# A change to a kernel

A Trainium2 kernel in Tile. Each change is traced through the code before it is run; then its result is given, and at the end why.

## The inputs

From the reference program:

~~~python
D_MODEL = 1024
BATCH = 1
SEQ = 512
DEPTH = 2
CTX_LEN = 256
GRID_W = 64
EPS = 1e-6
ROPE_BASE = 10000.0
Q_BLOCK = 128
f32 = jnp.float32
H_A = 4
DH_A = 64
DV_A = 2 * DH_A
A_W = H_A * DV_A
H_B = 4
DH_B = 128
B_W = H_B * DH_B
GDN_CHUNK = 64
CONV_K = 5
H_C = 8
DH_C = 128
WIN_R = 8
WIN_C = 16
MIX_ODD = H_C * DH_C
MIX_EVEN = A_W + B_W
EVEN_IN = 3 * A_W + 4 * B_W + 4 * H_B
EVEN_CUTS = [A_W, 2 * A_W, 3 * A_W, 3 * A_W + 3 * B_W, 3 * A_W + 4 * B_W]
FF_HIDDEN = ((8 * D_MODEL // 3 + 255) // 256) * 256
N_EVEN = (DEPTH + 1) // 2
N_ODD = DEPTH // 2
kernel_name = "hybrid_diffattn_gdn_natten_trunk"
_drawn_inputs = setup_inputs
def setup_inputs(seed: int = 0) -> dict:
    key = jax.random.key(seed)
    ks = jax.random.split(key, 24)
    d = D_MODEL
    nrm = lambda k, shape, s: jax.random.normal(k, shape, f32) * s
    dt = jnp.exp(jax.random.uniform(ks[17], (N_EVEN, 2, H_B), f32, math.log(1e-3), math.log(1e-1)))
    return {
        "x": nrm(ks[0], (BATCH, SEQ, d), 1.0),
        "c": nrm(ks[1], (BATCH, d), 1.0),
        "ctx": nrm(ks[2], (BATCH, CTX_LEN, d), 1.0),
        "c_ctx": nrm(ks[3], (d,), 1.0),
        "ada_w": nrm(ks[4], (DEPTH, d, 6 * d), 0.5 * d ** -0.5),
        "ada_b": nrm(ks[5], (DEPTH, 6 * d), 0.01),
        "norm_mix": 1.0 + nrm(ks[6], (DEPTH, d), 0.02),
        "norm_ffn": 1.0 + nrm(ks[7], (DEPTH, d), 0.02),
        "ffn_w_in": nrm(ks[8], (DEPTH, d, 2 * FF_HIDDEN), d ** -0.5),
        "ffn_w_out": nrm(ks[9], (DEPTH, FF_HIDDEN, d), FF_HIDDEN ** -0.5),
        "even_w_in": nrm(ks[10], (N_EVEN, d, EVEN_IN), d ** -0.5),
        "even_w_out": nrm(ks[11], (N_EVEN, MIX_EVEN, d), MIX_EVEN ** -0.5),
        "diff_qk_gain": 1.0 + nrm(ks[12], (N_EVEN, 2, DH_A), 0.02),
        "diff_lambda": nrm(ks[13], (N_EVEN, 4, DH_A), 0.1),
        "diff_subln": 1.0 + nrm(ks[14], (N_EVEN, DV_A), 0.02),
        "gdn_conv": nrm(ks[15], (N_EVEN, CONV_K, 3 * B_W), CONV_K ** -0.5),
        "gdn_a_log": jnp.log(jax.random.uniform(ks[16], (N_EVEN, 2, H_B), f32, 1.0, 16.0)),
        "gdn_dt_bias": dt + jnp.log(-jnp.expm1(-dt)),
        "gdn_norm": 1.0 + nrm(ks[18], (N_EVEN, DH_B), 0.02),
        "odd_w_in": nrm(ks[19], (N_ODD, d, 3 * MIX_ODD), d ** -0.5),
        "odd_w_out": nrm(ks[20], (N_ODD, MIX_ODD, d), MIX_ODD ** -0.5),
        "na_qk_gain": 1.0 + nrm(ks[21], (N_ODD, 2, DH_C), 0.02),
        "na_rpb": nrm(ks[22], (N_ODD, H_C, 2 * WIN_R - 1, 2 * WIN_C - 1), 0.02),
    }
def setup_inputs(seed=0):
    import zlib
    import numpy as np
    out = dict(_drawn_inputs(seed))
    spreads = {}
    factors = {'ada_b': 3.51,
     'norm_mix': 8.0,
     'norm_ffn': 6.656,
     'diff_qk_gain': 8.0,
     'diff_lambda': 8.0,
     'diff_subln': 58.067,
     'gdn_norm': 8.0,
     'na_qk_gain': 8.0,
     'na_rpb': 200.0}
    for name, (base, spread) in spreads.items():
        noise = np.random.default_rng([zlib.crc32(name.encode()), seed]).standard_normal(out[name].shape)
        drawn = base * np.exp(spread * noise) if base else spread * noise
        out[name] = __import__('jax').numpy.asarray(drawn.astype(out[name].dtype))
    for name, factor in factors.items():
        out[name] = (out[name] * factor).astype(out[name].dtype)
    return out
~~~

## The kernel

This version passes the check below. Parts that the changes do not touch are left out, as marked.

~~~python
import math
from contextlib import ExitStack
import concourse.bass as bass
import concourse.tile as tile
from concourse import mybir
F32 = mybir.dt.float32
F32R = mybir.dt.float32r
I32 = mybir.dt.int32
AF = mybir.ActivationFunctionType
ALU = mybir.AluOpType
AX = mybir.AxisListType
PSUM = bass.MemoryType.PSUM
D = 1024
NC_TOK = 256
NL_TOK = 512
NT = NC_TOK + NL_TOK
KT = 8
EPS = 1e-6
# ... lines 19 to 21 left out
LAT = slice(256, 768)
# ... lines 23 to 26 left out
def const_layout():
# ... lines 28 to 30 left out
    def add(name, a):
        a = np.ascontiguousarray(a, np.float32).reshape(128, -1)
        o = sum(x.shape[1] for x in parts)
        CONST_W[name] = (o, a.shape[1])
        parts.append(a)
# ... lines 36 to 50 left out
    col = (t % 64).astype(np.float32)
# ... lines 52 to 54 left out
    return np.concatenate(parts, axis=1)
# ... lines 56 to 58 left out
LAB = [""]
def lab(name):
    LAB[0] = name
    MARK(name)
# ... lines 63 to 70 left out
        self.done = set()
    def add(self, gen, prio, name=None, after=(), cls=0):
        self.s.append([gen, prio, self.t, name, set(after), name or "", cls])
# ... lines 74 to 97 left out
def build(tc, a, out, dbg=None):
    nc = tc.nc
    V, G, S, T, DMA = nc.vector, nc.gpsimd, nc.scalar, nc.tensor, nc.sync
    es = ExitStack()
    with es:
        cp = es.enter_context(tc.tile_pool(name="cp", bufs=1))
        hp = es.enter_context(tc.tile_pool(name="hp", bufs=1))
        wp = es.enter_context(tc.tile_pool(name="wp", bufs=4))
# ... lines 106 to 108 left out
        DMA.dma_start(out=cst, in_=a["cst"])
        def cc(name):
            o, n = CONST_W[name]
            return cst[:, o:o + n]
        ident, ones = cc("ident"), cc("le")[:, 127:128]
# ... lines 114 to 121 left out
            st = wp.tile([128, n], F32, name="st", tag="st", bufs=2)
# ... lines 123 to 127 left out
            hi = wp.tile([128, n], F32R, name="whi", tag="whi", bufs=3)
# ... lines 129 to 134 left out
        def mm3(ps, pairs, pace=0):
# ... lines 136 to 147 left out
        def rsqrt(pool, v, n, tag="rs"):
            y = pool.tile([128, n], F32, name="rs_y", tag=tag + "y")
            t = pool.tile([128, n], F32, name="rs_t", tag=tag + "t")
            vh = pool.tile([128, n], F32, name="rs_v", tag=tag + "v")
            V.tensor_scalar(out=y.bitcast(I32), in0=v.bitcast(I32), scalar1=1, scalar2=None, op0=ALU.logical_shift_right)
            V.tensor_scalar(out=y.bitcast(I32), in0=y.bitcast(I32), scalar1=-1.0, scalar2=float(0x5F375A86), op0=ALU.mult, op1=ALU.add)
            V.tensor_scalar(out=vh, in0=v, scalar1=-0.5, scalar2=None, op0=ALU.mult)
            for _ in range(3):
                V.tensor_tensor(out=t, in0=y, in1=y, op=ALU.mult)
                V.tensor_tensor(out=t, in0=t, in1=vh, op=ALU.mult)
                V.scalar_tensor_tensor(out=y, in0=t, scalar=1.5, in1=y, op0=ALU.add, op1=ALU.mult)
            return y
        scT = ct("scT", [128, KT, 32])
        V.memset(scT, 0.0)
        S.activation(out=scT[:, :, 0:2], in_=cvec, func=AF.Silu)
# ... lines 163 to 211 left out
        def norm_mod(x, av, sv, pool, psp, mk, lat_only=False, perm=False):
# ... lines 213 to 217 left out
            for k in range(KT):
                sq = ssq if k == 0 else pool.tile([128, NT], F32, name="sq", tag="sq", bufs=2)
# ... lines 220 to 226 left out
            t0 = tts[0]
# ... lines 228 to 238 left out
            for k in range(KT):
                t = pool.tile([128, NT], F32, name="nt", tag="nt", bufs=2)
                for s, sl in segs:
# ... lines 242 to 248 left out
                    V.scalar_tensor_tensor(
                        out=lo[k][:, sl], in0=t[:, sl], scalar=sv[s][:, k:k + 1], in1=hi[k][:, sl].bitcast(F32),
                        op0=ALU.add, op1=ALU.subtract,
                    )
            return hi, lo
        env = dict(locals())
        import types
        kx = types.SimpleNamespace(**env)
        dr = es.enter_context(tc.tile_pool(name="dr", bufs=1, space=bass.MemoryType.DRAM))
        kx.mixd = [dr.tile([128, NT], F32, name=f"mixd{i}", tag=f"mixd{i}") for i in range(4)]
        kx.mixa = [dr.tile([128, NT], F32, name=f"mixa{i}", tag=f"mixa{i}") for i in range(4)]
        kx.qkvd = [[dr.tile([128, 772], F32, name=f"qkvd{i}{z}", tag=f"qkvd{i}{z}") for z in range(3)] for i in range(4)]
        kx.x1d = [dr.tile([128, NT], F32, name=f"x1d{c}", tag=f"x1d{c}") for c in range(KT)]
        kx.rawd = [dr.tile([128, 6, 256], F32, name=f"rawd{i}", tag=f"rawd{i}") for i in range(6)]
        kx.sgd = [dr.tile([128, NT], F32, name=f"sgd{i}", tag=f"sgd{i}") for i in range(4)]
        with tc.tile_pool(name="x0", bufs=1) as x0p, tc.tile_pool(name="x0s", bufs=2, space=PSUM) as x0s:
            x = []
            for k in range(KT):
                t = x0p.tile([128, NT], F32, name=f"x0_{k}", tag=f"x0_{k}")
                DMA.dma_start(out=t, in_=a["xT"][:, k, :])
                x.append(t)
            def stage0(src, n):
                st = x0p.tile([128, n], F32, name="st0", tag="st0", bufs=12)
                if src is not None:
                    DMA.dma_start(out=st, in_=src)
# ... lines 274 to 278 left out
        if dbg == "h0":
            for k in range(KT):
                t = cp.tile([128, 512], F32, name="dbg", tag="dbg")
                V.tensor_tensor(out=t, in0=hi[k][:, LAT].bitcast(F32), in1=lo[k][:, LAT].bitcast(F32), op=ALU.add)
                DMA.dma_start(out=out[:, k, :], in_=t)
            return
        x = l0_mixer(kx, hi, lo, es)
        if dbg == "x1":
            for k in range(KT):
                DMA.dma_start(out=out[:, k, :], in_=x[k][:, LAT])
            return
        if dbg == "c1":
            for k in range(KT):
                DMA.dma_start(out=out[:, k, 0:256], in_=x[k][:, CTX])
                DMA.dma_start(out=out[:, k, 256:512], in_=x[k][:, CTX])
            return
        ffn(kx, x, 0, False)
        if dbg == "x2":
            for k in range(KT):
                DMA.dma_start(out=out[:, k, :], in_=x[k][:, LAT])
            return
        l1_mixer(kx, x)
        if dbg == "x3":
            for k in range(KT):
                DMA.dma_start(out=out[:, k, :], in_=x[k][:, LAT])
            return
        ffn(kx, x, 1, True)
        for k in range(KT):
            DMA.dma_start(out=out[:, k, :], in_=x[k][:, LAT])
def tok_off(c):
    return 128 * c if c < 2 else 260 + 128 * (c - 2)
# ... lines 310 to 316 stand in the diff
        dn = es.enter_context(tc.tile_pool(name="dn", bufs=1))
        dp = es.enter_context(tc.tile_pool(name="dp", bufs=2, space=PSUM))
        mp = es2.enter_context(tc.tile_pool(name="mp", bufs=1))
        ma = es3.enter_context(tc.tile_pool(name="ma", bufs=1, side="right"))
# ... lines 321 to 324 left out
        def mt(name, shape, bufs=1, dt=F32, tag=None):
            return mp.tile(shape, dt, name=name, tag=tag or name, bufs=bufs)
        def at(name, shape, bufs=1, dt=F32, tag=None):
            return ma.tile(shape, dt, name=name, tag=tag or name, bufs=bufs)
        def dps(n):
            return dp.tile([128, n], F32, name="d", tag="d")
# ... lines 331 to 334 left out
        def load(name, shape):
            t = mt(name, shape)
            DMA.dma_start(out=t, in_=a[name])
            return t
        lab("setup")
        convw = load("convw", [128, 12, 5])
# ... lines 341 to 348 stand in the diff
        zrow = mt("kin", [128, 772])[:, 0:768].rearrange("p (a b) -> p a b", b=128)
        V.memset(zrow, 0.0)
        xd = {}
        for d in range(2):
            for w in range(2):
                xd[d, w] = drp.tile([6 * CS], F32, name=f"xd{d}{w}", tag=f"xd{d}{w}")
# ... lines 355 to 360 stand in the diff
            wk = []
            for k0, k1 in ((0, 3), (3, 6), (6, 8)) if i == 0 else ((0, 4), (4, 8)):
                wh, wl = wsplit(a[f"w0v{i}"][:, k0 * n:k1 * n], (k1 - k0) * n)
                wk += [(wh[:, j * n:j * n + n], wl[:, j * n:j * n + n]) for j in range(k1 - k0)]
            for tt in range(6):
# ... lines 366 to 376 stand in the diff
            for sl in (CTX, LAT):
                ps = dps(sl.stop - sl.start)
                mm3(ps, [
                    (wh[:, k * 128:k * 128 + 128], wl[:, k * 128:k * 128 + 128], hi[k][:, sl], lo[k][:, sl])
# ... lines 381 to 384 left out
        def gates():
            lab("gates")
            n48 = [128, 6, 8]
            beta = mt("beta", n48)
            nbeta = mt("nbeta", n48)
# ... lines 390 to 393 left out
            ea = mt("ea", [128, 8])
            S.activation(out=ea, in_=alog, func=AF.Exp)
            gtmp = mt("kin", [128, 772])
            z, e, w, u = (gtmp[:, 48 * i:48 * i + 48].rearrange("p (t g) -> p t g", g=8) for i in range(4))
            V.tensor_tensor(out=z, in0=gts[:, :, 8:16], in1=dtb.unsqueeze(1).to_broadcast(n48), op=ALU.add)
# ... lines 399 to 411 left out
            la = mt("la", n48)
            V.scalar_tensor_tensor(
                out=la, in0=z, scalar=-1.0, in1=ea.unsqueeze(1).to_broadcast(n48), op0=ALU.mult, op1=ALU.mult
# ... lines 415 to 417 left out
            for d, (inc, exc) in enumerate((("le", "gt"), ("ge", "lt"))):
                r = la[:, :, 4 * d:4 * d + 4]
                T.matmul(out=gp[:, 0, :, 4 * d:4 * d + 4], lhsT=cc(inc), rhs=r, start=True, stop=True)
                T.matmul(out=gp[:, 1, :, 4 * d:4 * d + 4], lhsT=cc(exc), rhs=r, start=True, stop=True)
            T.matmul(out=gp[:, 2], lhsT=ones.to_broadcast([128, 128]), rhs=la, start=True, stop=True)
            ge = mt("gexp", [128, 3, 6, 8])
            S.activation(out=ge, in_=gp, func=AF.Exp)
            neg = mt("neg", n48)
            V.tensor_scalar(out=neg, in0=ge[:, 0], scalar1=-1.0, scalar2=None, op0=ALU.mult)
            gt_.update(beta=beta, nbeta=nbeta, la=la, eg=ge[:, 0], kgs=ge[:, 1], egl=ge[:, 2], neg=neg)
            yield 1100, 0
        def conv_unit(tix, src, dst):
            cin = dn.tile([128, 776], F32, name="cin", tag="cin", bufs=1)
            for o, n in ((0, 2), (258, 4), (774, 2)):
                V.memset(cin[:, o:o + n], 0.0)
            def ev(ps, sl):
                o = sl.start + (2 if sl.start == 0 else 6)
                S.activation(out=cin[:, o:o + ps.shape[1]], in_=ps, func=AF.Copy)
            yield from fm_unit(src, ev)
            cv = dn.tile([128, 772], F32, name="cv", tag="xc", bufs=1)
# ... lines 438 to 444 left out
        def transposes(src_of, dst_evict, gap=700, psf=pps):
            for hf in range(2):
                ps = psf([128, 3, 128])
                for i in range(3):
                    T.transpose(out=ps[:, i, :], in_=src_of(3 * hf + i), identity=ident)
                dst_evict(ps, hf)
                yield 330, (0 if hf == 0 else gap)
        def b_dense(h):
            lab(f"Bd{h}")
# ... lines 454 to 456 left out
        def b_pre(h):
            lab(f"Bp{h}")
            kr = mt("kin", [128, 772])
            DMA.dma_start(out=kr, in_=kx.qkvd[h][0])
            qT = mt("qT", [128, 772], bufs=2)
            DMA.dma_start(out=qT, in_=kx.qkvd[h][1])
            ss = mt("ss", [128, 12])
            ktok = mt("ktok", [128, 6, 128], bufs=2)
            def ev_k(ps, hf):
                S.activation(out=ktok[:, 3 * hf:3 * hf + 3, :], in_=ps, func=AF.Copy)
                for i in range(3):
                    c = 3 * hf + i
                    S.activation(out=ps[:, i, :], in_=ps[:, i, :], func=AF.Square, accum_out=ss[:, c:c + 1])
            def ev_q(ps, hf):
                for i in range(3):
                    c = 6 + 3 * hf + i
                    S.activation(out=ps[:, i, :], in_=ps[:, i, :], func=AF.Square, accum_out=ss[:, c:c + 1])
            yield from transposes(lambda c: kr[:, tok_off(c):tok_off(c) + 128], ev_k, 0, qps)
            yield from transposes(lambda c: qT[:, tok_off(c):tok_off(c) + 128], ev_q, 0, qps)
            V.tensor_scalar(out=ss, in0=ss, scalar1=EPS, scalar2=None, op0=ALU.add)
            r = rsqrt(mp, ss, 12, tag="l2")
            rq = mt("rq", [128, 6], bufs=2)
            V.tensor_scalar(out=rq, in0=r[:, 6:12], scalar1=128.0 ** -0.5, scalar2=None, op0=ALU.mult)
            G.tensor_tensor(out=ktok, in0=ktok, in1=r[:, 0:6].unsqueeze(2).to_broadcast([128, 6, 128]), op=ALU.mult)
            vr = mt("kin", [128, 772])
            DMA.dma_start(out=vr, in_=kx.qkvd[h][2])
            vtok = mt("vtok", [128, 6, 128], bufs=2)
            yield from transposes(
                lambda c: vr[:, tok_off(c):tok_off(c) + 128],
                lambda ps, hf: S.activation(out=vtok[:, 3 * hf:3 * hf + 3, :], in_=ps, func=AF.Copy), 5000, qps,
            )
            kT = mt("kT", [128, 6, 128])
            yield from transposes(
                lambda c: ktok[:, c, :],
                lambda ps, hf: S.activation(out=kT[:, 3 * hf:3 * hf + 3, :], in_=ps, func=AF.Copy), 700, qps,
            )
            lab(f"Bg{h}")
            decs = []
            for d in range(2):
                inc, exc = (("le", "gt"), ("ge", "lt"))[d]
                Lm = mt("kin", [128, 772])[:, 0:768].rearrange("p (a b) -> p a b", b=128)
                G.tensor_tensor(
                    out=Lm, in0=cc(exc).unsqueeze(1).to_broadcast([128, 6, 128]),
                    in1=gt_["la"][:, :, 4 * d + h:4 * d + h + 1].to_broadcast([128, 6, 128]), op=ALU.mult,
                )
                dec = mt("dec", [128, 6, 128], bufs=4)
                for hf in range(2):
                    ps = qps([128, 3, 128])
                    for i in range(3):
                        T.matmul(out=ps[:, i, :], lhsT=Lm[:, 3 * hf + i, :], rhs=cc(inc), start=True, stop=True)
                    S.activation(out=dec[:, 3 * hf:3 * hf + 3, :], in_=ps, func=AF.Exp)
# ... lines 508 to 514 stand in the diff
                ps = qps([128, 3, 128])
                for i in range(3):
                    c = 3 * hf + i
                    T.matmul(out=ps[:, i, :], lhsT=kT[:, c, :], rhs=qT[:, tok_off(c):tok_off(c) + 128], start=True, stop=True)
                for d in range(2):
# ... lines 520 to 522 left out
                for i in range(3):
                    c = 3 * hf + i
                    T.matmul(out=ps[:, i, :], lhsT=kT[:, c, :], rhs=kT[:, c, :], start=True, stop=True)
                for d in range(2):
                    for i in range(3):
                        c = 3 * hf + i
                        V.scalar_tensor_tensor(
                            out=decs[d][:, c, :], in0=ps[:, i, :], scalar=gt_["nbeta"][:, c, 4 * d + h:4 * d + h + 1],
# ... lines 531 to 533 left out
            for d in range(2):
                md = drp.tile([6 * CS], F32, name="md", tag="md", bufs=2)
                DR.dma_start(out=full_ap(md), in_=decs[d])
                DR.dma_start(out=MB2[64:112] if d else MB[0:48, :].rearrange("p (j i) -> p j i", i=16), in_=diag_ap(md))
            NMs = decs
# ... lines 539 to 545 stand in the diff
                    out=pv, in0=MB2[:, i, 0:i].unsqueeze(1).to_broadcast([112, i, i]),
# ... lines 547 to 553 stand in the diff
                    src = Z if w == d else ZT
                    DR.dma_start(out=diag_ap(xd[d, w]), in_=src[64 * d:64 * d + 48])
            bst[h] = dict(qT=qT, rq=rq, ktok=ktok, kT=kT, vtok=vtok, aq=aqs, NM=NMs, X=[], Xt=[])
            yield 0, 10000
        def b_load(h):
            lab(f"Bl{h}")
            for d in range(2):
                X = mt("X", [128, 6, 128], bufs=2)
                Xt = mt("Xt", [128, 6, 128], bufs=4)
                DR.dma_start(out=X, in_=full_ap(xd[d, 0]))
                DR.dma_start(out=Xt, in_=full_ap(xd[d, 1]))
                bst[h]["X"].append(X)
                bst[h]["Xt"].append(Xt)
            yield 0, 4000
        def b_inv(h, d):
            lab(f"Bi{h}{d}")
            st = bst[h]
            X, Xt, NM = st["X"][d], st["Xt"][d], st["NM"][d]
            for b in (16, 32, 64):
                msk = cc(("yf" if d == 0 else "yb") + str(b))
                xsel = X.rearrange("p c (P two b) -> p (c P) two b", two=2, b=b)[:, :, d, :]
# ... lines 575 to 578 left out
                Y = mt("Y", [128, 6, 64], bufs=2)
                V.tensor_tensor(out=Y, in0=yp, in1=msk.unsqueeze(1).to_broadcast([128, 6, 64]), op=ALU.mult)
                yield 1300, 900
                if b == 64:
                    rows = slice(64 * d, 64 * d + 64)
                    for hf in range(2):
                        ps = pps([128, 3, 128])
                        for i in range(3):
                            T.matmul(out=ps[rows, i, :], lhsT=Y[:, 3 * hf + i, :], rhs=Xt[:, 3 * hf + i, :], start=True, stop=True)
                        xh = Xt[rows, 3 * hf:3 * hf + 3, :]
                        V.tensor_tensor(out=xh, in0=ps[rows], in1=xh, op=ALU.add)
                        yield 650, (0 if hf == 0 else 900)
# ... lines 591 to 596 left out
                yield from transposes(
                    lambda c: X[:, c, :],
                    lambda ps, hf: S.activation(out=Xt[:, 3 * hf:3 * hf + 3, :], in_=ps, func=AF.Copy), 900,
# ... lines 600 to 602 left out
        def b_scan(h, d):
            lab(f"Bsc{h}{d}")
            st = bst[h]
            if h not in oaccs:
                oaccs[h] = mt("oacc", [128, 6, 128], bufs=2)
                seens[h] = set()
            oacc, seen = oaccs[h], seens[h]
            qT, ktok, vtok = st["qT"], st["ktok"], st["vtok"]
            Xt, aq = st["Xt"][d], st["aq"][d]
            order = ([0, 1, 2, 3, 4, 5], [1, 0, 5, 4, 3, 2])[d]
            col = 4 * d + h
            Wt = st["NM"][d]
            for hf in range(2):
                h3 = slice(3 * hf, 3 * hf + 3)
                kn = mt("Y", [128, 6, 64], bufs=2).rearrange("p a b -> p (a b)").rearrange("p (a b) -> p a b", b=128)
                V.tensor_tensor(out=kn, in0=ktok[:, h3, :], in1=gt_["neg"][:, h3, col:col + 1].to_broadcast([128, 3, 128]), op=ALU.mult)
                ps = pps([128, 3, 128])
                for i in range(3):
                    T.matmul(out=ps[:, i, :], lhsT=kn[:, i, :], rhs=Xt[:, 3 * hf + i, :], start=True, stop=True)
                S.activation(out=Wt[:, h3, :], in_=ps, func=AF.Copy)
                yield 650, (0 if hf == 0 else 700)
            def accum(c, ps, scale=None):
# ... lines 625 to 630 left out
                else:
                    if scale is None:
                        V.tensor_copy(out=o, in_=ps)
                    else:
                        S.activation(out=o, in_=ps, func=AF.Copy, scale=scale)
                    seen.add(c)
            s0 = None
            for stp, c in enumerate(order):
                u = mt("u", [128, 128], bufs=2)
                up = pps([128, 2, 128])
                T.matmul(out=up[:, 0, :], lhsT=Xt[:, c, :], rhs=vtok[:, c, :], start=True, stop=s0 is None)
                if s0 is not None:
                    T.matmul(out=up[:, 0, :], lhsT=Wt[:, c, :], rhs=s0, start=False, stop=True)
                    T.matmul(out=up[:, 1, :], lhsT=qT[:, tok_off(c):tok_off(c) + 128], rhs=s0, start=True, stop=True)
                S.activation(out=u, in_=up[:, 0, :], func=AF.Copy, scale=gt_["beta"][:, c, col:col + 1])
                if s0 is not None:
# ... lines 647 to 653 stand in the diff
                    T.matmul(out=so[:, 0, :], lhsT=kg, rhs=u, start=True, stop=True)
                T.matmul(out=so[:, 1, :], lhsT=aq[:, c, :], rhs=u, start=True, stop=True)
                if stp < 5:
                    s1 = mt(f"s{d}", [128, 128], bufs=2)
                    if s0 is None:
                        V.tensor_copy(out=s1, in_=so[:, 0, :])
                    else:
                        V.scalar_tensor_tensor(
                            out=s1, in0=s0, scalar=gt_["egl"][:, c, col:col + 1], in1=so[:, 0, :], op0=ALU.mult, op1=ALU.add
# ... lines 663 to 666 left out
        def b_post(h):
            lab(f"postb{h}")
            yield from post(oaccs[h], bst[h]["rq"], gdnn, h, "b")
        def post(o, rq, gain, kt, tag):
            ss = mt("pss" + tag, [128, 6])
            junk = mt("u", [128, 128], bufs=2)
            for c in range(6):
                S.activation(out=junk, in_=o[:, c, :], func=AF.Square, accum_out=ss[:, c:c + 1])
            v = mt("pv" + tag, [128, 6])
            if rq is not None:
                V.tensor_tensor(out=ss, in0=ss, in1=rq, op=ALU.mult)
                V.tensor_tensor(out=ss, in0=ss, in1=rq, op=ALU.mult)
            V.tensor_scalar(out=v, in0=ss, scalar1=1.0 / 128.0, scalar2=EPS, op0=ALU.mult, op1=ALU.add)
            r = rsqrt(mp, v, 6, tag="po" + tag)
            if rq is not None:
                V.tensor_tensor(out=r, in0=r, in1=rq, op=ALU.mult)
            G.tensor_tensor(out=o, in0=o, in1=r.unsqueeze(2).to_broadcast([128, 6, 128]), op=ALU.mult)
            yield 0, 6000
            yield from transposes(
                lambda c: o[:, c, :],
                lambda ps, hf: S.activation(out=o[:, 3 * hf:3 * hf + 3, :], in_=ps, func=AF.Copy, scale=gain),
            )
            if kt == 3:
                last.append(o)
            else:
                S.dma_start(out=kx.mixd[kt], in_=o.rearrange("p c i -> p (c i)"))
        def a_dense(h):
            lab(f"Ad{h}")
            ws = [wsplit(a["w0qk"][h, half], 1024) for half in range(2)]
            for tt in range(6):
                ps = dps(256)
                mm3(ps, [
                    (hi[k][:, tt * 128:tt * 128 + 128], lo[k][:, tt * 128:tt * 128 + 128],
# ... lines 700 to 709 stand in the diff
            def ev(ps, sl):
                S.activation(out=sg[:, sl], in_=ps, func=AF.Silu)
            yield from fm_unit(a["w0g"][h], ev)
            S.dma_start(out=kx.sgd[h], in_=sg)
        def sps(shape):
            return sp.tile(shape, F32, name="t", tag="t")
        lab("setupA")
        again = at("again", [128, 2, 64])
        DMA.dma_start(out=again, in_=a["again"])
        dlam = at("dlam", [128, 4, 64], tag="e", bufs=2)
# ... lines 720 to 727 stand in the diff
        dl = dlam.rearrange("p (u w) f -> p u w f", w=2)
        V.tensor_tensor(out=lamt, in0=dl[:, :, 0, :], in1=dl[:, :, 1, :], op=ALU.mult)
        V.tensor_reduce(out=lam2, in_=lamt, op=ALU.add, axis=AX.X)
        S.activation(out=lam2, in_=lam2, func=AF.Exp)
        V.tensor_tensor(out=nlam, in0=lam2[:, 1:2], in1=lam2[:, 0:1], op=ALU.subtract)
        V.tensor_scalar(out=nlam, in0=nlam, scalar1=-LAM_INIT, scalar2=None, op0=ALU.add)
        subs = at("subs", [128, 1])
        V.tensor_scalar(out=subs, in0=subl, scalar1=1.0 - LAM_INIT, scalar2=None, op0=ALU.mult)
        def etile():
            return at("e", [128, NT], bufs=2)
        def a_attn(h):
            lab(f"Ap{h}")
            vo = 128 * (h % 2)
            vt = at("av", [128, 6, 128])
# ... lines 742 to 776 stand in the diff
            class U:
                pass
            def score(u, m):
                if m == 0:
                    u.E, u.acc = [], at("aac", [128, 2], bufs=2)
                    u.nm = at("anm", [128, 2], bufs=2)
                E = etile()
                u.E.append(E)
                n = 128 * u.nk
                ps = sp.tile([128, 1024], F32, name="S", tag="S")
                o = 0
                for sl in u.segs:
                    w = sl.stop - sl.start
                    T.matmul(out=ps[:, o:o + w], lhsT=qTt[64 * m:64 * m + 64, u.tt, :], rhs=kf[64 * m:64 * m + 64, sl], start=True, stop=True)
                    o += w
                nm = u.nm[:, m:m + 1]
                V.tensor_reduce(out=nm, in_=ps[:, 0:n], op=ALU.max, axis=AX.X)
                V.tensor_scalar(out=nm, in0=nm, scalar1=-0.125, scalar2=None, op0=ALU.mult)
                S.activation(out=E[:, 0:n], in_=ps[:, 0:n], func=AF.Exp, scale=0.125, bias=nm, accum_out=u.acc[:, m:m + 1])
                return (1300 if u.lat else 430), 1500
            def comb(u):
                u.r12 = at("ar12", [128, 2], bufs=2)
                cf = at("acf", [128, 1], bufs=2)
                V.reciprocal(out=u.r12, in_=u.acc)
                V.scalar_tensor_tensor(out=cf, in0=u.acc[:, 0:1], scalar=nlam, in1=u.r12[:, 1:2], op0=ALU.mult, op1=ALU.mult)
# ... lines 802 to 804 left out
            def fin(u):
                PT = at("PT", [128, 6, 128])
                for k0 in range(0, u.nk, 3):
                    n = min(3, u.nk - k0)
                    ps = sps([128, 3, 128])
                    for i in range(n):
                        T.transpose(out=ps[:, i, :], in_=u.E[1][:, 128 * (k0 + i):128 * (k0 + i) + 128], identity=ident)
                    S.activation(out=PT[:, k0:k0 + n, :], in_=ps[:, 0:n, :], func=AF.Copy)
                    yield 330, 300
                ov = sps([128, 128])
                for i in range(u.nk):
                    T.matmul(out=ov, lhsT=PT[:, i, :], rhs=vt[:, u.kts[i], :], start=(i == 0), stop=(i == u.nk - 1))
                S.activation(out=osb[:, u.tt, :], in_=ov, func=AF.Copy, scale=u.r12[:, 0:1])
                yield 215 * u.nk, 0
            prev = None
            for tt in (2, 3, 4, 5, 0, 1):
                u = U()
                u.tt, u.lat = tt, tt >= 2
# ... lines 823 to 826 left out
                if prev:
                    yield from fin(prev)
# ... lines 829 to 831 left out
            yield from fin(prev)
            lab(f"posta{h}")
            ss = at("pss", [128, 6])
            junk = etile()[:, 0:128]
            for c in range(6):
                S.activation(out=junk, in_=osb[:, c, :], func=AF.Square, accum_out=ss[:, c:c + 1])
            V.tensor_scalar(out=ss, in0=ss, scalar1=1.0 / 128.0, scalar2=EPS, op0=ALU.mult, op1=ALU.add)
            r = rsqrt(ma, ss, 6, tag="apo")
            G.tensor_tensor(out=osb, in0=osb, in1=r.unsqueeze(2).to_broadcast([128, 6, 128]), op=ALU.mult)
            mo = at("PT", [128, 6, 128])
            yield 0, 4000
            for hf in range(2):
                ps = sps([128, 3, 128])
                for i in range(3):
                    T.transpose(out=ps[:, i, :], in_=osb[:, 3 * hf + i, :], identity=ident)
                S.activation(out=mo[:, 3 * hf:3 * hf + 3, :], in_=ps, func=AF.Copy, scale=subs)
# ... lines 848 to 850 left out
        DENSE = 3
        def adas():
            for l, b in ((0, 1), (0, 2)):
                yield from kx.ada_gen(l, b, psp=dp, mk="d", gap=0, kg=1)
        ada_it = adas()
        def filled(gen, n):
            for y in gen:
                yield y
                keep = LAB[0]
                for _ in range(n):
                    next(ada_it, None)
                lab(keep)
        hi2, lo2 = {}, {}
        def split(k, m):
            hi2[k] = kx.hp.tile([128, NT], F32R, name=f"hhi{k}", tag=f"hhi{k}")
            lo2[k] = kx.hp.tile([128, NT], F32R, name=f"hlo{k}", tag=f"hlo{k}")
            S.activation(out=hi2[k], in_=m, func=AF.Copy)
            V.tensor_tensor(out=lo2[k], in0=m, in1=hi2[k].bitcast(F32), op=ALU.subtract)
        def mix_in(k, src, gate=None):
            m = kx.wstage(None, 1024)[:, 0:NT]
            DMA.dma_start(out=m, in_=src)
            if gate is not None:
                g = kx.wstage(None, 1024)[:, 0:NT]
                DMA.dma_start(out=g, in_=gate)
                G.tensor_tensor(out=m, in0=m, in1=g, op=ALU.mult)
            split(k, m)
        def out_part(xc, c, wh, wl, wo, kts):
            for s, sl in ((1, CTX), (0, LAT)):
                ps = dps(sl.stop - sl.start)
# ... lines 880 to 886 left out
        def out1():
            lab("out1")
            for k in range(6):
                if k < 3:
                    mix_in(k, kx.mixa[k])
                else:
                    mix_in(k, kx.mixd[k - 3], kx.sgd[k - 3])
            for c in range(KT):
                xc = dn.tile([128, 776], F32, name="xc", tag=("cin", "xc")[c % 2])[:, 0:NT]
                DMA.dma_start(out=xc, in_=a["xT"][:, c, :])
                wh, wl = wsplit(a["w0outa"][c], 768)
# ... lines 898 to 911 stand in the diff
            w.add(b_load(h), 0, f"load{h}", {f"pre{h}"} | ({f"inv{h - 1}0", f"inv{h - 1}1"} if h else set()), 0)
            for d in range(2):
# ... lines 914 to 920 stand in the diff
        es3.close()
        xp = xes.enter_context(tc.tile_pool(name="xp", bufs=1, side="right"))
        x = [xp.tile([128, NT], F32, name=f"x{k}", tag=f"x{k}") for k in range(KT)]
        lab("out2")
        mix_in(6, kx.mixa[3])
        g = kx.wstage(None, 1024)[:, 0:NT]
        DMA.dma_start(out=g, in_=kx.sgd[3])
        m = last[0].rearrange("p c i -> p (c i)")
        V.tensor_tensor(out=m, in0=m, in1=g, op=ALU.mult)
        split(7, m)
        for z in range(2):
            wh, wl = wsplit(a["w0outb"][z], 1024)
            for c in range(4 * z, 4 * z + 4):
                DMA.dma_start(out=x[c], in_=kx.x1d[c])
                out_part(x[c], c, wh, wl, 256 * (c % 4), [6, 7])
# ... lines 936 to 941 stand in the diff
    return bass.AP(f.tensor, f.offset, [[128, 128], [CS, 6], [1, 128]])
def diag_ap(t):
    f = t[:]
    return bass.AP(f.tensor, f.offset, [[16 * 128 + 16, 48], [128, 16], [1, 16]])
def ffn(kx, x, l, lat_only):
    tc, nc, a = kx.tc, kx.nc, kx.a
    V, G, S, T, DMA = nc.vector, nc.gpsimd, nc.scalar, nc.tensor, nc.sync
    scal = kx.scal
    segs = [(0, LAT)] if lat_only else [(1, CTX), (0, LAT)]
    with tc.tile_pool(name="fp", bufs=2) as fp, tc.tile_pool(name="fs", bufs=2, space=PSUM) as fs:
# ... lines 952 to 954 left out
        def astage(src, n):
            st = fp.tile([128, n], F32, name="ast", tag="ast", bufs=2)
            DMA.dma_start(out=st, in_=src)
            return st
        def adas():
            for b in range(3):
                yield from kx.ada_gen(1, b, fs, "ax", stage=astage, kg=KT)
# ... lines 962 to 964 left out
        for gi, (t0, ng) in enumerate(GROUPS):
            mids = []
            for t in range(t0, t0 + ng):
                ws = []
                for z in range(2):
                    ada_step()
                    lab(f"ffi{l}{gi}")
                    ws.append(kx.wsplit(a["wfi"][l, t, z], 1024))
                mh = fp.tile([128, NT], F32R, name="mh", tag="mh", bufs=8)
                ml = fp.tile([128, NT], F32R, name="ml", tag="ml", bufs=8)
                for s, sl in segs:
                    n = sl.stop - sl.start
                    pss = []
                    for z in range(2):
# ... lines 979 to 984 left out
                        pss.append(ps)
# ... lines 986 to 988 left out
                    S.activation(out=mh[:, sl], in_=sg, func=AF.Copy)
                    V.tensor_tensor(out=ml[:, sl], in0=sg, in1=mh[:, sl].bitcast(F32), op=ALU.subtract)
                mids.append((mh, ml))
            for c in range(KT):
                ada_step()
                lab(f"ffo{l}{gi}")
# ... lines 995 to 1006 left out
def l1_mixer(kx, x):
    tc, nc, a = kx.tc, kx.nc, kx.a
    V, G, S, T, DMA = nc.vector, nc.gpsimd, nc.scalar, nc.tensor, nc.sync
    scal, ident, mm3, wsplit = kx.scal, kx.ident, kx.mm3, kx.wsplit
    with tc.tile_pool(name="l1n", bufs=1) as np_, tc.tile_pool(name="l1ns", bufs=2, space=PSUM) as nps:
# ... lines 1012 to 1014 left out
    with tc.tile_pool(name="l1", bufs=2) as lp, tc.tile_pool(name="l1d", bufs=3, space=PSUM) as dp, \
            tc.tile_pool(name="l1s", bufs=2, space=PSUM) as sp, tc.tile_pool(name="l1m", bufs=3, space=PSUM) as pp:
        nag = lp.tile([128, 2], F32, name="nag", tag="nag", bufs=1)
        DMA.dma_start(out=nag, in_=a["nag"])
# ... lines 1019 to 1029 left out
        def head(h, qraw):
            hp2 = h % 2
            lab(f"L{h}d")
            raw = lp.tile([128, 10, 128], F32, name="raw", tag="raw", bufs=1)
# ... lines 1034 to 1044 left out
            sq = lp.tile([128, 10, 128], F32, name="sq", tag="sq", bufs=1)
            S.activation(out=sq[:, 0:6, :], in_=raw[:, 0:6, :], func=AF.Square)
            S.activation(out=sq[:, 6:10, :], in_=qraw[:, :, 128 * hp2:128 * hp2 + 128], func=AF.Square)
            ss = lp.tile([128, 10], F32, name="ss", tag="ss", bufs=1)
# ... lines 1049 to 1116 left out
        for c in range(KT):
# ... lines 1118 to 1122 left out
            xv = x[c][:, LAT].rearrange("p (r c) -> p r c", r=8)
# ... lines 1124 to 1161 left out
    for gi, (t0, ng) in enumerate(GROUPS):
# ... lines 1163 to 1209 left out
~~~

## The check

Each version is built for the chip and then run in the instruction-level simulator with its race detector on. The run must end, and the outputs must be finite and agree with the reference within bounds. A version can fail by a data race, a semaphore race, a deadlock, NaN or inf, wrong values, a read of memory that it has not written, or a refusal by the build. The simulator fills memory that was never written with NaN and refuses most reads of bytes that still belong to an earlier tile. Tile gives a tile its slot at its first write; tiles of one tag take their slots in the order in which the code first writes them, while other ready work may be reordered; a deadlock over slots is found when the kernel is built.

## Change 1, to the kernel above

~~~diff
--- before.py
+++ after.py
@@ -310,7 +310,7 @@
 def l0_mixer(kx, hi, lo, xes):
     tc, nc, a = kx.tc, kx.nc, kx.a
     V, G, S, T, DMA = nc.vector, nc.gpsimd, nc.scalar, nc.tensor, nc.sync
-    DR = nc.sync
+    DR = nc.gpsimd
     cc, ident, ones, wsplit, mm3, rsqrt, scal = kx.cc, kx.ident, kx.ones, kx.wsplit, kx.mm3, kx.rsqrt, kx.scal
     es, es2, es3 = ExitStack(), ExitStack(), ExitStack()
     with es:
@@ -341,8 +341,8 @@
         alog = load("alog", [128, 8])
         dtb = load("dtb", [128, 8])
         gdnn = load("gdnn", [128, 1])
-        MB2 = mt("MB2", [112, 16, 16])
-        Z = mt("Z", [112, 16, 16])
+        MB2 = at("MB2", [112, 16, 16])
+        Z = at("Z", [112, 16, 16])
         V.memset(MB2, 0.0)
         V.memset(Z, 0.0)
         V.memset(Z.rearrange("p a b -> p (a b)")[:, 0:256:17], 1.0)
@@ -355,6 +355,16 @@
                 DR.dma_start(out=full_ap(xd[d, w]), in_=zrow)
         gts = mt("gts", [128, 6, 16])
         gt_ = {}
+        def rawt():
+            return dn.tile([128, 2, 256], F32, name="ar", tag="ar", bufs=3)
+        later = []
+        def aged(gen):
+            for y in gen:
+                yield y
+                for it in later:
+                    it[0] -= 1
+                while later and later[0][0] <= 0:
+                    later.pop(0)[1]()
         def vpair(i):
             lab("vpair")
             n = 272 if i == 0 else 256
@@ -366,11 +376,13 @@
                 ts = slice(tt * 128, tt * 128 + 128)
                 ps = dps(n)
                 mm3(ps, [(hi[k][:, ts], lo[k][:, ts], wk[k][0], wk[k][1]) for k in range(KT)])
-                ar = dn.tile([128, 256], F32, name="ar", tag="ar", bufs=2)
-                S.activation(out=ar, in_=ps[:, 0:256], func=AF.Copy)
+                if tt % 2 == 0:
+                    ar = rawt()
+                S.activation(out=ar[:, tt % 2, :], in_=ps[:, 0:256], func=AF.Copy)
                 if i == 0:
                     V.tensor_copy(out=gts[:, tt, :], in_=ps[:, 256:272])
-                S.dma_start(out=kx.rawd[4 + i][:, tt, :], in_=ar)
+                if tt % 2:
+                    S.dma_start(out=kx.rawd[4 + i][:, tt - 1:tt + 1, :], in_=ar)
                 yield 2600, 0
         def fm_unit(src, evict):
             wh, wl = wsplit(src, 1024)
@@ -508,7 +520,7 @@
                     yield 650, 0
                 G.tensor_tensor(out=dec, in0=dec, in1=cc(inc).unsqueeze(1).to_broadcast([128, 6, 128]), op=ALU.mult)
                 decs.append(dec)
-            MB = mt("MB", [112, 256])
+            MB = at("MB", [112, 256])
             aqs = [mt("aq", [128, 6, 128], bufs=4) for d in range(2)]
             for hf in range(2):
                 h3 = slice(3 * hf, 3 * hf + 3)
@@ -539,7 +551,7 @@
             yield 0, 8000
             lab(f"Bs{h}")
             V.tensor_copy(out=MB2[0:48], in_=MB[0:48].rearrange("p (j i) -> p i j", i=16))
-            prod = mt("MB", [112, 256])
+            prod = at("MB", [112, 256])
             for i in range(1, 16):
                 pv = prod[:, 0:i * i].rearrange("p (c j) -> p c j", j=i)
                 V.tensor_tensor(
@@ -547,7 +559,7 @@
                     in1=Z[:, 0:i, 0:i].rearrange("p j c -> p c j"), op=ALU.mult,
                 )
                 V.tensor_reduce(out=Z[:, i, 0:i], in_=pv, op=ALU.add, axis=AX.X)
-            ZT = mt("MB", [112, 16, 16])
+            ZT = at("MB", [112, 16, 16])
             V.tensor_copy(out=ZT, in_=Z.rearrange("p a b -> p b a"))
             for d in range(2):
                 for w in range(2):
@@ -647,7 +659,7 @@
                     accum(c, up[:, 1, :], gt_["eg"][:, c, col:col + 1])
                 if stp < 5:
                     kg = mt("kg", [128, 128], bufs=2)
-                    G.tensor_scalar(out=kg, in0=ktok[:, c, :], scalar1=gt_["kgs"][:, c, col:col + 1], scalar2=None, op0=ALU.mult)
+                    V.tensor_scalar(out=kg, in0=ktok[:, c, :], scalar1=gt_["kgs"][:, c, col:col + 1], scalar2=None, op0=ALU.mult)
                 yield 650, 700
                 so = pps([128, 2, 128])
                 if stp < 5:
@@ -700,10 +712,57 @@
                      ws[k // 4][0][:, (k % 4) * 256:(k % 4) * 256 + 256], ws[k // 4][1][:, (k % 4) * 256:(k % 4) * 256 + 256])
                     for k in range(KT)
                 ])
-                ar = dn.tile([128, 256], F32, name="ar", tag="ar", bufs=2)
-                S.activation(out=ar, in_=ps, func=AF.Copy)
-                S.dma_start(out=kx.rawd[h][:, tt, :], in_=ar)
+                if tt % 2 == 0:
+                    ar = rawt()
+                S.activation(out=ar[:, tt % 2, :], in_=ps, func=AF.Copy)
+                if tt % 2:
+                    a_prep(h, tt - 1, ar)
                 yield 2600, 0
+        def scratch():
+            return dn.tile([128, 776], F32, name="scr", tag="cin", bufs=1)[:, 0:NT]
+        def a_prep(h, t0, ar):
+            lab(f"Ap{h}")
+            ss = at("ass", [128, 8])
+            sq = scratch()[:, 0:512]
+            S.activation(out=sq, in_=ar.rearrange("p t i -> p (t i)"), func=AF.Square)
+            V.tensor_reduce(out=ss, in_=sq.rearrange("p (g f) -> p g f", f=64), op=ALU.add, axis=AX.X)
+            V.tensor_scalar(out=ss, in0=ss, scalar1=1.0 / 64.0, scalar2=EPS, op0=ALU.mult, op1=ALU.add)
+            r = rsqrt(ma, ss, 8, tag="ar")
+            rg = ar.rearrange("p t (g f) -> p (t g) f", f=64)
+            G.tensor_tensor(out=rg, in0=rg, in1=r.unsqueeze(2).to_broadcast([128, 8, 64]), op=ALU.mult)
+            for z in range(2):
+                av = ar[:, :, 128 * z:128 * z + 128].rearrange("p t (m f) -> p t m f", f=64)
+                G.tensor_tensor(out=av, in0=av, in1=again[:, z, :].unsqueeze(1).unsqueeze(1).to_broadcast([128, 2, 2, 64]), op=ALU.mult)
+            if t0 >= 2:
+                xv = ar.rearrange("p t (g f two) -> p t g f two", g=4, two=2)
+                x0, x1 = xv[:, :, :, :, 0], xv[:, :, :, :, 1]
+                cosv, sinv = (
+                    cc(n).rearrange("p (t f) -> p t f", f=32)[:, t0 - 2:t0, :].unsqueeze(2).to_broadcast([128, 2, 4, 32])
+                    for n in ("cos", "sin")
+                )
+                tmp = scratch()[:, 0:512].rearrange("p (i t g f) -> p i t g f", i=2, t=2, g=4)
+                ta, tb = tmp[:, 0], tmp[:, 1]
+                V.tensor_tensor(out=ta, in0=x0, in1=sinv, op=ALU.mult)
+                G.tensor_tensor(out=tb, in0=x1, in1=sinv, op=ALU.mult)
+                V.tensor_tensor(out=x0, in0=x0, in1=cosv, op=ALU.mult)
+                G.tensor_tensor(out=x1, in0=x1, in1=cosv, op=ALU.mult)
+                V.tensor_tensor(out=x0, in0=x0, in1=tb, op=ALU.subtract)
+                V.tensor_tensor(out=x1, in0=x1, in1=ta, op=ALU.add)
+            def fin():
+                keep = LAB[0]
+                lab(f"Ap{h}")
+                for z in range(2):
+                    ps = dps(256).rearrange("p (t i) -> p t i", i=128)
+                    av = ar[:, :, 128 * z:128 * z + 128]
+                    for i in range(2):
+                        T.transpose(out=ps[:, i, :], in_=av[:, i, :], identity=ident)
+                    S.activation(out=av, in_=ps, func=AF.Copy)
+                S.dma_start(out=kx.rawd[h][:, t0:t0 + 2, :], in_=ar)
+                if t0 == 4:
+                    w.done.add(f"Ap{h}")
+                lab(keep)
+            later.append([DEFER, fin])
+            lab(f"Ad{h}")
         def g_unit(h):
             lab(f"G{h}")
             sg = dn.tile([128, 776], F32, name="cin", tag="cin", bufs=1)[:, 0:NT]
@@ -720,8 +779,6 @@
         DMA.dma_start(out=dlam, in_=a["dlam"])
         subl = at("subl", [128, 1])
         DMA.dma_start(out=subl, in_=a["subl"])
-        cosv = cc("cos").rearrange("p (t f) -> p t f", f=32).unsqueeze(2).to_broadcast([128, 4, 2, 32])
-        sinv = cc("sin").rearrange("p (t f) -> p t f", f=32).unsqueeze(2).to_broadcast([128, 4, 2, 32])
         lamt = at("lamt", [128, 2, 64], tag="e", bufs=2)
         lam2 = at("lam2", [128, 2])
         nlam = at("nlam", [128, 1])
@@ -742,35 +799,9 @@
             DMA.dma_start(out=vt, in_=kx.rawd[4 + h // 2][:, :, vo:vo + 128])
             qTt = at("aqT", [128, 6, 128])
             kTt = at("akT", [128, 6, 128])
-            for z, dst in ((1, kTt), (0, qTt)):
-                zs = slice(128 * z, 128 * z + 128)
-                raw = at("araw", [128, 6, 128])
-                DMA.dma_start(out=raw, in_=kx.rawd[h][:, :, zs])
-                ss = at("ass", [128, 12])
-                sq = etile()
-                S.activation(out=sq.rearrange("p (t i) -> p t i", i=128), in_=raw, func=AF.Square)
-                V.tensor_reduce(out=ss, in_=sq.rearrange("p (g f) -> p g f", f=64), op=ALU.add, axis=AX.X)
-                V.tensor_scalar(out=ss, in0=ss, scalar1=1.0 / 64.0, scalar2=EPS, op0=ALU.mult, op1=ALU.add)
-                r = rsqrt(ma, ss, 12, tag="ar")
-                r12 = raw.rearrange("p t (m f) -> p (t m) f", m=2)
-                G.tensor_tensor(out=r12, in0=r12, in1=r.unsqueeze(2).to_broadcast([128, 12, 64]), op=ALU.mult)
-                G.tensor_tensor(out=r12, in0=r12, in1=again[:, z, :].unsqueeze(1).to_broadcast([128, 12, 64]), op=ALU.mult)
-                xv = raw[:, 2:6, :].rearrange("p t (m f two) -> p t m f two", m=2, two=2)
-                x0, x1 = xv[:, :, :, :, 0], xv[:, :, :, :, 1]
-                ta, tb = (etile()[:, 0:512].rearrange("p (i t m f) -> p i t m f", i=2, t=4, m=2) for _ in range(2))
-                V.tensor_tensor(out=ta[:, 0], in0=x0, in1=cosv, op=ALU.mult)
-                G.tensor_tensor(out=ta[:, 1], in0=x1, in1=sinv, op=ALU.mult)
-                V.tensor_tensor(out=tb[:, 0], in0=x0, in1=sinv, op=ALU.mult)
-                G.tensor_tensor(out=tb[:, 1], in0=x1, in1=cosv, op=ALU.mult)
-                V.tensor_tensor(out=x0, in0=ta[:, 0], in1=ta[:, 1], op=ALU.subtract)
-                V.tensor_tensor(out=x1, in0=tb[:, 0], in1=tb[:, 1], op=ALU.add)
-                yield 0, 8000
-                for hf in range(2):
-                    ps = sps([128, 3, 128])
-                    for i in range(3):
-                        T.transpose(out=ps[:, i, :], in_=raw[:, 3 * hf + i, :], identity=ident)
-                    S.activation(out=dst[:, 3 * hf:3 * hf + 3, :], in_=ps, func=AF.Copy)
-                    yield 330, 200
+            DMA.dma_start(out=kTt, in_=kx.rawd[h][:, :, 128:256])
+            DMA.dma_start(out=qTt, in_=kx.rawd[h][:, :, 0:128])
+            yield 0, 3000
             lab(f"Aa{h}")
             kf = kTt.rearrange("p t i -> p (t i)")
             osb = at("osb", [128, 6, 128])
@@ -898,14 +929,15 @@
                 out_part(xc, c, wh, wl, 0, range(6))
                 DMA.dma_start(out=kx.x1d[c], in_=xc)
                 yield 6000, 0
-        w.add(vpair(0), 0, "vp0", (), DENSE)
+        w.add(aged(vpair(0)), 0, "vp0", (), DENSE)
         w.add(gates(), 0, "gates", ("vp0",), 1)
         units = [("Bd0", b_dense(0), ("vp0",)), ("Ad0", a_dense(0), ()), ("Bd1", b_dense(1), ()), ("Bd2", b_dense(2), ()),
                  ("Ad1", a_dense(1), ()), ("vp1", vpair(1), ()), ("Bd3", b_dense(3), ()), ("Ad2", a_dense(2), ()),
-                 ("Ad3", a_dense(3), ()), ("G0", filled(g_unit(0), 4), ()), ("G1", filled(g_unit(1), 4), ()), ("G2", filled(g_unit(2), 4), ()),
-                 ("G3", filled(g_unit(3), 4), ()), ("out1", filled(out1(), 2), ("att2", "post2"))]
+                 ("Ad3", a_dense(3), ()), ("G0", g_unit(0), ()), ("G1", g_unit(1), ()), ("G2", g_unit(2), ()),
+                 ("G3", g_unit(3), ()), ("out1", out1(), ("att2", "post2"))]
+        fill = dict(Ad2=1, Ad3=1, G0=3, G1=3, G2=3, G3=3, out1=2)
         for i, (nm, gen, deps) in enumerate(units):
-            w.add(gen, 10 + i, nm, deps, DENSE)
+            w.add(aged(filled(gen, fill.get(nm, 0))), 10 + i, nm, deps, DENSE)
         w.add(ada_it, 30, "ada", ("out1",), DENSE)
         for h in range(4):
             w.add(b_pre(h), 1, f"pre{h}", {f"Bd{h}", "gates"} | ({f"pre{h - 1}"} if h else set()), 1)
@@ -914,7 +946,7 @@
                 w.add(b_inv(h, d), 3, f"inv{h}{d}", {f"load{h}"}, 0)
                 w.add(b_scan(h, d), 2, f"scan{h}{d}", {f"inv{h}{d}"}, 0)
             w.add(b_post(h), 4, f"post{h}", {f"scan{h}0", f"scan{h}1"}, 0)
-            deps = {f"Ad{h}"} | ({"vp1"} if h == 2 else set()) | ({f"att{h - 1}"} if h else set())
+            deps = {f"Ap{h}"} | ({"vp1"} if h == 2 else set()) | ({f"att{h - 1}"} if h else set())
             w.add(a_attn(h), 5, f"att{h}", deps, 2)
         w.run()
         tc.cur_priority = w.pc[DENSE]
@@ -936,6 +968,7 @@
         es2.close()
         w.close()
     return x
+DEFER = 3
 CS = 8 * (16 * 128 + 16)
 def full_ap(t):
     f = t[:]
~~~

### Trace

1. Hunks in order.
- `DR` moves from the sync queue to the gpsimd queue: zero fill of `xd`, `md` store/load, `diag_ap(xd)` stores, and X/Xt loads.
- `MB2`, `Z`, `MB` (three uses) move from pool `mp` to `ma`.
- New `rawt` (tag "ar", [128,2,256], bufs 3), list `later`, wrapper `aged`.
- `vpair` stores two token tiles per DMA.
- `kg` moves from G to V.
- `a_dense` calls `a_prep`. That does norm, gain and rope on a pair, with scratch in tag "cin" and a deferred `fin` that transposes through PSUM tag "d".
- `a_attn` loses its preparation and loads `kTt`/`qTt` directly.
- Units get `aged(filled(...))` with new fill counts. `att{h}` waits for `Ap{h}`. `DEFER = 3`.

2. DR on gpsimd. Do the DMAs fit this issuer? All are plain F32 to F32, neither transposed nor cast. `diag_ap` is 48 x 16 runs of 16 floats, so 768 runs, and `full_ap` is 128 x 6 = 768 runs. Bounds: CS = 8 x 2064 = 16512. `full_ap` reaches 127 x 128 + 127 = 16383 inside each CS. `diag_ap` reaches 47 x 2064 + 15 x 128 + 15 = 98943, below 99072. Does zero fill precede the diagonal store? Queue order alone would not settle it, because the Trainium skill says two DMAs on one queue do not complete in order. Both name the same DRAM tile `xd[d, w]`, so the tracker puts a completion wait between them. The same holds for `md` store then load. Closed.

3. `MB2`, `Z`, `MB` in `ma`. `at` is defined above their first use. Their last users are in `b_pre`, all inside `w.run()`, and `es3.close()` comes after it. The MB chain is DMA in, copied to `MB2`, then `prod`, then `ZT`, one slot, each released by its last reader before the next first write. Partitions are 112 as before. `MB2[48:64]` is still covered by `V.memset(MB2, 0.0)`. Closed.

4. Space. `mp` loses 3 x 1024 B. `ma` gains 3072 and loses `araw` 6 x 128 x 4 = 3072, with small savings in `ass` and the rsqrt tiles (12 wide to 8). `dn` goes from 2 x 1024 to 3 x 2048, so +4096. Net growth is about +0.9 KiB. The constant widths and several tiles are left out, so the total cannot be formed. This remains open but small.

5. Does `vpair` cover `rawd`? tt=0 takes a tile and writes row 0. tt=1 writes row 1 and stores `[:, 0:2, :]`. tt=3 stores 2:4 and tt=5 stores 4:6. All six rows are written, and both halves of `ar` are filled before the DMA. `vt` reads `[:, :, vo:vo+128]`, shape [128,6,128]. Good.

6. `aged` and the three "ar" slots, by hand in Ad1. tt=0: tile A. tt=1: `a_prep`, entry [3]; resume gives 2. tt=2: tile B; resume 1. tt=3: entry B [3]; resume gives A 0 and B 2, so fin(A). tt=4: tile C takes a slot with only B live; B 1. tt=5: entry C [3]; resume gives B 0 and fin(B), C 2. Next is vp1: tt=0 takes a tile with C live, C 1; tt=1 stores; C 0, fin(C). The maximum live is two or three. Ad2 into Ad3: C of Ad2 is at 2, tile A of Ad3 is taken, C 1, then A's prep and fin(C), with A at 2. Three are never exceeded. The last yield of a unit is resumed in order to end it, so its decrement happens. No slot cycle.

7. Does `Ap3` ever become done? After Ad3, C stands at 2. G0's `fm_unit` loops over CTX and LAT; its yield line is left out, but G1 to G3 follow and supply trips. fin then runs `w.done.add("Ap3")`. out1 needs att2, hence Ap2, which is finished during Ad3. No circular wait. The name `w` was a loop index in setup, yet by the time fin runs it is the object on which `w.add` and `w.run` are called, and the class has `self.done = set()`. The scheduler's body is left out, so its reading of `done` is not visible beyond that.

8. `a_prep` shapes. `ss` [128,8]; `sq` 512 wide split by 64 gives 8 groups, in (t, g) order. `rg` merges t (stride 256) and g (stride 64, 4 of them), which is regular. Gain `av` is [128,2,2,64], z=0 for q and z=1 for k, as before. Rope view: 256 = 4 x 32 x 2, so x0 is [128,2,4,32], three free dims. cos slice `t0 - 2:t0`: t0=2 gives 0:2 and t0=4 gives 2:4. t0=0 skips, as context did before. tmp 2 x 2 x 4 x 32 = 512.

9. Is the rope arithmetic safe in place? `ta = x0*sin` and `tb = x1*sin` are issued before `x0 *= cos` and `x1 *= cos`. Then x0 - tb and x1 + ta. These equal the old formulas. V on even words and G on odd words of one tile: either the tracker orders them or the words are disjoint. ta and tb are disjoint halves of one tile. GpSimd operands are all SBUF. Sound.

10. Tag "cin" with bufs 1. `sq` is last read by the reduce, then tmp is first written. Could a `cin` or `sg` of another unit be alive? Those live across yields inside conv or G units, while `a_prep` runs only inside `a_dense`. All are DENSE units listed one after another with rising priority. `fin`, the only part that runs inside other units, takes no "cin". Even so, the scheduler lines that keep units whole are unseen.

11. fin in PSUM. `dps(256)` viewed [128,2,128] is 1 KiB, one bank. Each z takes a tile, two transposes, one ScalarE copy, then release. The transpose reads `av` before the copy writes it, and that WAR is tracked. If `ada_gen` holds one "d" slot across steps, fin still cycles through the other. The result is features by tokens in `ar[:, i, z part]`, so `rawd[h][:, t, 128:256]` is the k transpose of tile t. The loads give `kTt` and `qTt` exactly as `dst` held before. Rows 64m of q and k keep the m split.

12. Ordering of loads: `att{h}` starts once fin with t0 == 4 has been traced, and fins pop in order, so all three stores are traced earlier. The tracker on the DRAM tile supplies the waits.

13. Ada fill. out1's gate needs enough `ada_it` steps first. Old: 4 steps x y yields x 4 units = 16y. New: 6 + 6 + 12y. With y = 2 that is 36 against 32; y = 3 gives 48 against 48. The count only drops if y is 4 or more, while `fm_unit` shows two slices. Ad2 with one step also holds two weight tiles of the three "whi" slots; whether `ada_gen` takes "whi" is left out, though ffn's `stage=astage` shows it takes a single F32 stage tile, so "st" is the likely tag.

14. `kg` on V: SBUF in, [128,1] scalar, F32, legal. Its slot and reader are unchanged. Rsqrt tiles in `ma` with tag "ar" plus y/t/v are no longer shared with `a_attn`, which uses "apo".

15. Weighing. No certain fault appears. Remaining: about 1 KiB of growth against an unseen total, and the unseen scheduler. The riskiest new access is the `kTt`/`qTt` load of data stored by deferred fins; `w.done.add(f"Ap{h}")` after the last store, with `deps = {f"Ap{h}"}`, closes it. The forecast is that the version passes, with a space refusal as the next likeliest.

Verdict before the run: it passes the check (chance of passing: 80 in 100).

### Result

The version passed the check.

## Why change 1 passed

A near version deadlocked:

~~~text
DeadlockException: Deadlock detected!
Tile av_3964 (needed by I-3965, InstDMACopy from kernel.py::799) is waiting for a slot of tag 'av' (without tag= or offset=, a tile's tag is its name) of pool 'ma' (bufs=1); all of that tag's slots are held by av_1566.
Tile ar_1233 (needed by I-1234, InstActivation from kernel.py::717) is waiting for a slot of tag 'ar' (without tag= or offset=, a tile's tag is its name) of pool 'dn' (bufs=2); all of that tag's slots are held by ar_1081, ar_994.
[cut]
~~~

From that version to this one (the hunks that bear on the fault; 7 others are left out):

~~~diff
--- before.py
+++ after.py
@@ -357,5 +357,5 @@
         gt_ = {}
         def rawt():
-            return dn.tile([128, 2, 256], F32, name="ar", tag="ar", bufs=2)
+            return dn.tile([128, 2, 256], F32, name="ar", tag="ar", bufs=3)
         later = []
         def aged(gen):
@@ -968,5 +969,5 @@
         w.close()
     return x
-DEFER = 6
+DEFER = 3
 CS = 8 * (16 * 128 + 16)
 def full_ap(t):
~~~

The tightest place is tag `ar`. In `a_dense`, a tile from `rawt()` is held until its deferred `fin` has transposed and stored it, and `fin` fires only when later DENSE yields count its entry down.

With `DEFER = 3`, the tt=1 entry goes 2, 1, 0 over the yields of tt=1, 2 and 3. `fin(A)` is therefore traced before tt=4 first writes the third tile. At most two tiles await release by trace order; `bufs=3` leaves one spare.

The near version had `DEFER = 6` and `bufs=2`. Tile A's entry stands at 3 after tt=3, so tt=4 needs a third slot while the `fin` calls that would free one are traced later. The message shows this: `ar_1233` waits while `ar_1081, ar_994` hold both slots. Likely the later `fin` cannot overtake, because its `dps(256)` tiles come after the `d` tiles of tt=4 and tt=5, which fill that two-slot tag. The `av` wait is likely a consequence.

Three slots with `DEFER = 6` (not run) would hold inside one unit. By trace order, first at Ad1 to vp1 and again at Ad2 to Ad3, the next unit's first tile is then a fourth while A's entry stands at 1; whether that would deadlock is not settled here.

The deciding rule, that tiles of one tag get slots in the code's order of first writes, comes from the stated check; the message confirms the held slots. The near version gave no program.

On a chip. No chip run of this version is shown, and a pass in the simulator leaves that open.

The trace in hindsight. Right outcome, and step 6 decided it by running the countdown against the slots.

One loose count there is false: step 6, "The maximum live is two or three". Its own trips give two: B with C, C with the next unit's A, C with the vp1 tile. Other counts hold: 98943 below 99072, 768 runs, ada steps 36 against 32, and growth of 4096 - 3072 - 64 = 960 bytes per partition, by unpadded tile sizes.

The pass settles step 4's unseen space total, step 7's unseen reading of `done`, step 10's unseen unit order and step 13's fill for this build and check. Steps 7, 10 and 13 rested on left-out scheduler, `fm_unit` or `ada_gen` lines, and step 13's staging tag was a guess. Step 15 named the `kTt`/`qTt` load as riskiest; the near run points to the `ar` slots.

To carry over. When a change defers the last reader of a pooled tile by a count of later yields, run that count against the tag's `bufs`, including across adjacent units, and check that the deferred release is traced before the first write needing its slot.
